# A change to a kernel

A Trainium2 kernel in Tile. Each change is traced through the code before it is run; then its result is given, and at the end why.

## The inputs

From the reference program:

~~~python
D_MODEL = 2048
BATCH = 1
SEQ = 256
DEPTH = 1
SSM_WIDTH = D_MODEL // 2
SSM_GROUP = 16
SSM_GROUPS = SSM_WIDTH // SSM_GROUP
SSM_STATE = 64
ATTN_WIDTH = D_MODEL - SSM_WIDTH
HEAD_DIM = 128
N_HEADS = ATTN_WIDTH // HEAD_DIM
DILATED_BRANCHES = ((128, 1), (512, 4), (2048, 16))
FFN_HIDDEN = ((8 * D_MODEL + 3 * 256 - 1) // (3 * 256)) * 256
IN_PROJ_WIDTH = SSM_WIDTH + 3 * ATTN_WIDTH
N_MOD = 6
DT_MIN = 1e-3
DT_MAX = 1e-1
NORM_EPS = 1e-6
MASK_VALUE = -1e30
DEPTH_2 = 2
GRID_W = 64
CTX_LEN = 256
ROPE_THETA = 10000.0
Q_BLOCK = 128
LN_EPS = 1e-6
RMS_EPS = 1e-6
A_HEADS = 8
A_Q_LORA = 768
A_KV_LORA = 512
A_NOPE = 128
A_ROPE = 64
A_V = 128
A_SCALE = (A_NOPE + A_ROPE) ** -0.5
B_HEADS = 8
B_KV_HEADS = 2
B_GROUP = B_HEADS // B_KV_HEADS
B_HEAD_DIM = 128
B_SCALE = B_HEAD_DIM ** -0.5
A_WIDTH = A_HEADS * A_V
B_WIDTH = B_HEADS * B_HEAD_DIM
ATTN_WIDTH_2 = A_WIDTH + B_WIDTH
C_EXPAND = 2
C_WIDTH = C_EXPAND * D_MODEL
C_GROUPS = 16
N_EVEN = (DEPTH_2 + 1) // 2
def setup_inputs(seed=0):
    out = dict(first_inputs(seed))
    for name, value in second_inputs(seed + 1).items():
        if name != "x":
            out[name + "_2"] = value
    return out
def setup_inputs(seed=0):
    import zlib
    import numpy as np
    out = dict(_drawn_inputs(seed))
    spreads = {}
    factors = {'norm1_w': 8.0,
     'ssm_a_re': 64.0,
     'ssm_a_im': 64.0,
     'ssm_log_dt': 64.0,
     'ssm_b_re': 64.0,
     'ssm_b_im': 64.0,
     'ssm_c_re': 64.0,
     'ssm_c_im': 64.0,
     'q_norm_w': 8.0,
     'k_norm_w': 8.0,
     'norm2_w': 8.0,
     'ctx_2': 8.0,
     'c_ctx_2': 5.682,
     'ada_b_2': 8.0,
     'ln_b_2': 4.135,
     'w_in_attn_2': 3.416,
     'wq_b_2': 8.0,
     'q_lora_norm_2': 8.0,
     'kv_lora_norm_2': 8.0,
     'wkv_b_2': 5.081,
     'q_norm_b_2': 24.734,
     'k_norm_b_2': 26.119,
     'w_out_attn_2': 3.517}
    for name, (base, spread) in spreads.items():
        noise = np.random.default_rng([zlib.crc32(name.encode()), seed]).standard_normal(out[name].shape)
        drawn = base * np.exp(spread * noise) if base else spread * noise
        out[name] = __import__('jax').numpy.asarray(drawn.astype(out[name].dtype))
    for name, factor in factors.items():
        out[name] = (out[name] * factor).astype(out[name].dtype)
    return out
~~~

## The kernel

This version passes the check below. Parts that the changes do not touch are left out, as marked.

~~~python
from contextlib import ExitStack
import concourse.bass as bass
import concourse.tile as tile
from concourse import mybir
from concourse._compat import with_exitstack
F32 = mybir.dt.float32
F32R = mybir.dt.float32r
I32 = mybir.dt.int32
AF = mybir.ActivationFunctionType
ALU = mybir.AluOpType
AX = mybir.AxisListType
PSUM = bass.MemoryType.PSUM
# ... lines 13 to 16 left out
ALPHA = 2.0 ** 0.5
# ... lines 18 to 30 left out
class Lane:
# ... lines 32 to 58 left out
    def finish(self):
        while not self.done:
            self._next()
@with_exitstack
def kernel_body(ctx: ExitStack, tc: tile.TileContext, A, out, stop=None, dump=None):
    nc = tc.nc
    V, S, G, PE, SY = nc.vector, nc.scalar, nc.gpsimd, nc.tensor, nc.sync
    const = ctx.enter_context(tc.tile_pool(name="const", bufs=1))
    wp = ctx.enter_context(tc.tile_pool(name="wp", bufs=1))
    sl = ctx.enter_context(tc.tile_pool(name="sl", bufs=1))
    wk = ctx.enter_context(tc.tile_pool(name="wk", bufs=1))
# ... lines 70 to 74 left out
    def uname(s):
        count[0] += 1
        return f"{s}_{count[0]}"
    def slab(shape, dt=F32):
        return sl.tile(shape, dt, name=uname("sl"), tag="sl", bufs=NSLAB)
    BUFS = {"wa": 3, "wb": 2, "wc": 2, "wd": 2}
    def w2(shape, tag="wa"):
        return (s2 if tag == "wd" else wk).tile(shape, F32, name=uname(tag), tag=tag, bufs=BUFS[tag])
    def small(shape, tag, dt=F32, bufs=3):
        return wk.tile(shape, dt, name=uname(tag), tag="st_" + tag + "_".join(map(str, shape)), bufs=bufs)
    def junk_tile():
        return wk.tile([128, 512], F32, name=uname("jk"), tag="jk", bufs=1)
    def ps_mm():
        return pp.tile([128, 512], F32, name=uname("mm"), tag="mm", bufs=4)
    def ps_tp():
        return pp.tile([128, 512], F32, name=uname("tp"), tag="tp", bufs=2)
    def ps_at():
        return pp.tile([128, 512], F32, name=uname("at"), tag="at", bufs=2)
    ident = const.tile([128, 128], F32)
# ... lines 94 to 96 left out
    def mm(o, l, r, start, stop):
        PE.matmul(o, l, r, start=start, stop=stop)
# ... lines 99 to 109 left out
    S.activation(out=condT[:, 0:16], in_=pc0[:, 0:16], func=AF.Silu)
# ... lines 111 to 115 left out
        V.tensor_scalar(out=w, in0=src, scalar1=float(scale), scalar2=EPS, op0=ALU.mult, op1=ALU.add)
        V.tensor_scalar(out=yi, in0=w.bitcast(I32), scalar1=1, scalar2=None, op0=ALU.logical_shift_right)
        V.tensor_scalar(out=yi, in0=yi, scalar1=-1, scalar2=0x5F3759DF, op0=ALU.mult, op1=ALU.add)
        V.tensor_scalar(out=w, in0=w, scalar1=-0.5, scalar2=None, op0=ALU.mult)
# ... lines 120 to 130 left out
    def split(src, hi, lo):
        S.copy(hi, src)
        V.tensor_sub(lo, src, hi.bitcast(F32))
    def transposes(src, n, nt, evac):
        cpb = 512 // (nt * 128)
        for c0 in range(0, n, cpb):
            m = min(cpb, n - c0)
            b = ps_tp()
            for c in range(m):
                for t in range(nt):
                    o = (c * nt + t) * 128
                    PE.transpose(b[:, o:o + 128], src(c0 + c, t), ident)
            evac(b[:, 0:m * nt * 128].rearrange("p (c n) -> p c n", c=m), c0, m)
    lanes = {}
# ... lines 145 to 149 left out
        raw = wp.tile([128, 2, 512], F32, name=uname("raw"), tag="raw", bufs=NRAW)
# ... lines 151 to 154 left out
        raw = wp.tile([128, 2, 512], F32, name=uname(tag), tag=tag, bufs=3)
# ... lines 156 to 158 left out
        raw = wp.tile([128, 2, 512], F32, name=uname("raw"), tag="raw", bufs=NRAW)
# ... lines 160 to 163 left out
        wh = wp.tile([128, 2, 512], F32R, name=uname("wh"), tag="wh", bufs=3)
# ... lines 165 to 168 left out
        ps = [ps_mm() for _ in range(2)]
# ... lines 170 to 178 left out
    def gemm(parts, W, r0, nk, c0, n, korder=None, stagger=0):
        ps = [ps_mm() for _ in parts]
        cols = c0 if isinstance(c0, list) else [(c0, n)]
        ks = korder or list(range(nk))
        held = []
# ... lines 184 to 198 left out
        return wp.tile([128, 1024], F32, name=uname("acc"), tag="acc", bufs=2)
    def ada_add(acc, raw, vec, kk, first=False):
# ... lines 201 to 226 left out
            raw = wp.tile([128, 2, 512], F32, name=uname("raw"), tag="raw", bufs=NRAW)
# ... lines 228 to 233 left out
    def to_cols(dsts, half, add, mul=None):
# ... lines 235 to 251 left out
    def ada_pe(W, bc, i, chunks, dst, add, mul=None):
# ... lines 253 to 276 left out
    g1, g2, gl, gf = [], [], [], []
# ... lines 278 to 282 left out
        def cols(dsts, add, mul=None):
# ... lines 284 to 296 left out
        for dsts, i, add in (((shl, shc), 0, 0.0), ((scl, scc), 1, 1.0)):
# ... lines 298 to 320 left out
    def modulate(act, xn, s_col, sh_col, ns, k0):
        cur = {}
        def evac(b, c0, m):
            if c0 == 0:
                cur["f"] = slab([128, 4, 256])
# ... lines 326 to 332 left out
    sp = b1.enter_context(tc.tile_pool(name="sp", bufs=1))
# ... lines 334 to 336 left out
    def load_x(src, t, h):
        xt = slab([128, 1024])
        SY.dma_start(xt, src[0, t * 128:(t + 1) * 128, h * 1024:(h + 1) * 1024])
        return xt
    uT = []
    def ssm():
        pool32 = []
        for _ in range(2):
            big = slab([32, 8, 128])
            pool32 += [big[:, i] for i in range(8)]
        s32 = pool32.pop
        are, aim = s32(), s32()
        SY.dma_start(are, A["ssm_a_re"][0].rearrange("(gg g2) n -> gg (g2 n)", g2=2))
        SY.dma_start(aim, A["ssm_a_im"][0].rearrange("(gg g2) n -> gg (g2 n)", g2=2))
        dtl = sp.tile([32, 2], F32, name=uname("dt"))
        SY.dma_start(dtl, A["ssm_log_dt"].rearrange("o (gg g2) -> (o gg) g2", g2=2))
        dt = sp.tile([32, 2], F32, name=uname("dt"))
        S.activation(out=dt, in_=dtl, func=AF.Exp)
# ... lines 355 to 366 left out
        for g in range(2):
            c = slice(64 * g, 64 * g + 64)
            V.tensor_scalar(out=mag[:, c], in0=are[:, c], scalar1=dt[:, g:g + 1], scalar2=None, op0=ALU.mult)
            V.tensor_scalar(out=ang[:, c], in0=aim[:, c], scalar1=dt[:, g:g + 1], scalar2=None, op0=ALU.mult)
        S.activation(out=mag, in_=mag, func=AF.Exp)
        trig = []
        BIG = 12582912.0
        for quarter in (0.25, 0.0):
            k = ts(ang, 1.0 / TWO_PI, ALU.mult, quarter, ALU.add)
            ts(k, BIG, ALU.add, o=k)
            ts(k, BIG, ALU.subtract, o=k)
# ... lines 378 to 385 left out
            trig.append(tt(r, mag, ALU.mult, o=r))
# ... lines 387 to 390 left out
        tt(den, t0, ALU.add, o=den)
        V.reciprocal(out=den, in_=den)
        nr = ts(abr, -1.0, ALU.add)
        zr = tt(nr, are, ALU.mult)
        tt(abi, aim, ALU.mult, o=t0)
        tt(zr, t0, ALU.add, o=zr)
        tt(zr, den, ALU.mult, o=zr)
        tt(nr, aim, ALU.mult, o=t0)
        zi = tt(abi, are, ALU.mult, o=nr)
        tt(zi, t0, ALU.subtract, o=zi)
        tt(zi, den, ALU.mult, o=zi)
        yield 1.5
        sm = sp.tile([128, 4, 32], F32, name="ssm_cols")
        b = ps_tp()
        for i, s in enumerate((abr, abi, zr, zi)):
            PE.transpose(b[:, i * 32:(i + 1) * 32], s, ident[0:32, 0:32])
# ... lines 407 to 410 left out
        def square(sr, si, dr, di):
            V.tensor_tensor(out=tmp[:, 0], in0=sr, in1=sr, op=ALU.mult)
            V.tensor_tensor(out=tmp[:, 1], in0=si, in1=si, op=ALU.mult)
            V.tensor_tensor(out=dr, in0=tmp[:, 0], in1=tmp[:, 1], op=ALU.subtract)
# ... lines 415 to 417 left out
        V.tensor_scalar(out=co[:, 1, 0], in0=co[:, 0, 1], scalar1=-1.0, scalar2=None, op0=ALU.mult)
# ... lines 419 to 421 left out
        def products(half):
            gs = slice(16 * half, 16 * half + 16)
            prt = [slab([128, 4, 256]) for _ in range(2)]
            pr = [prt[j // 4][:, j % 4] for j in range(8)]
            prs.append(pr)
            bre, bim = bb[:, half, 0], bb[:, half, 1]
            t1 = sp.tile([128, 256], F32, name=uname("ssm_t1"), tag="ssm_t1")
            def cmul(dr, di, ar, ai, br, bi):
# ... lines 430 to 433 left out
                V.tensor_tensor(out=dr, in0=dr, in1=t1, op=ALU.subtract)
# ... lines 435 to 442 left out
        def expand_b(half):
            bl = []
            for comp in range(2):
                ex = sp.tile([128, 16, 4, 2, 16], F32, name=uname("ssm_us"), tag="ssm_us", bufs=2)
                for j in range(4):
                    for g in range(2):
                        S.activation(out=ex[:, :, j, g], in_=prs[half][2 * j + comp].rearrange("p (g c) -> p g c", c=16),
                                     func=AF.Copy, scale=maskb[:, g:g + 1])
                bt = sp.tile([128, 16, 128], F32, name=uname("ssm_bl"), tag="ssm_bl", bufs=2)
                for q in range(4):
                    b = ps_tp()
                    for i in range(4):
                        PE.transpose(b[:, i * 128:(i + 1) * 128],
                                     ex[:, 4 * q + i].rearrange("p j g c -> p (j g c)"), ident)
                    S.copy(bt[:, 4 * q:4 * q + 4].rearrange("p g n -> p (g n)"), b)
                bl.append(bt)
                yield 0.5
            bls.append(bl)
        def expand_c(half):
            cl = []
            for comp in range(2):
                cx = w2([128, 4, 2, 64], "wb")
                for g in range(2):
                    S.activation(out=cx[:, :, g], in_=cn[:, comp, 4 * half:4 * half + 4], func=AF.Copy,
                                 scale=maskb[:, 2 + 2 * comp + g:3 + 2 * comp + g])
                ct = sp.tile([128, 4, 128], F32, name=uname("ssm_cl"), tag="ssm_cl", bufs=2)
                b = ps_tp()
                for kk in range(4):
                    PE.transpose(b[:, kk * 128:(kk + 1) * 128], cx[:, kk].rearrange("p g n -> p (g n)"), ident)
                S.copy(ct.rearrange("p k n -> p (k n)"), b)
                cl.append(ct)
                yield 0.5
            cls.append(cl)
        NT = 128
        def load(half, q):
            us = sp.tile([128, 16, NT], F32, name=uname("ssm_us"), tag="ssm_us", bufs=2)
            t0 = q * NT
            for j in range(4):
# ... lines 481 to 483 left out
                for i in range(4):
                    d = us[32 * j:32 * j + 32].rearrange("p (k i) n -> p i k n", i=4)[:, i]
                    copy = V.tensor_copy if half == q == 0 and i % 2 else S.copy
                    copy(d[:, :, z:NT], uT[half][32 * i:32 * i + 32, :, t0 + z - j:t0 + NT - j])
            return us
        def inputs(half, us):
            hq = sp.tile([128, 2, 16, NT], F32, name=uname("ssm_h"), tag="ssm_h", bufs=2)
            for comp in range(2):
                for g4 in range(4):
                    b = ps_at()
                    for g in range(4):
                        mm(b[:, g * NT:(g + 1) * NT], bls[half][comp][:, 4 * g4 + g], us[:, 4 * g4 + g], True, True)
                    S.copy(hq[:, comp, 4 * g4:4 * g4 + 4].rearrange("p g n -> p (g n)"), b)
            return hq
        def scan(half, q, hq, prev):
            cof = co[:, :, :, 16 * half:16 * half + 16]
            for m in range(NT // 4):
                cur = hq[:, :, :, 4 * m:4 * m + 4]
                for c in range(2):
                    tq = sp.tile([128, 2, 16, 4], F32, name=uname("ssm_tq"), tag="ssm_tq", bufs=2)
# ... lines 504 to 509 left out
        def outputs(half, q, hq):
            b = ps_at()
            for kk in range(4):
                for i in range(4):
                    for comp in range(2):
                        mm(b[32 * i:32 * i + 32, kk * NT:(kk + 1) * NT], cls[half][comp][:, kk, 32 * i:32 * i + 32],
                           hq[:, comp, 4 * kk + i], comp == 0, comp == 1)
            for kk in range(4):
                y_ = uT[half][:, kk, q * NT:(q + 1) * NT]
                V.scalar_tensor_tensor(out=y_, in0=y_, scalar=colv[:, C_D + 4 * half + kk:C_D + 4 * half + kk + 1],
# ... lines 520 to 526 left out
        for n, (half, q) in enumerate(runs):
            if q == 0:
                prev = sp.tile([128, 2, 16, 4], F32, name=uname("ssm_car"), tag="ssm_car")
                G.memset(prev, 0.0)
            else:
                car = sp.tile([128, 2, 16, 4], F32, name=uname("ssm_car"), tag="ssm_car")
# ... lines 533 to 541 left out
            prev = yield from scan(half, q, hq, prev)
            if q == 0:
                yield from expand_c(half)
            outputs(half, q, hq)
# ... lines 546 to 549 left out
    def ada_tiles(g, i, dst):
# ... lines 551 to 553 left out
        acc = (w2([128, 512]) if i else ada_acc())[:, 0:n]
        c0 = i * D + k0 * 128
        for r in range(0, ND, m):
            raw = wp.tile([128, m, n], F32, name=uname("raw"), tag="raw", bufs=NRAW)
            SY.dma_start(raw, w_ada[r * 128:(r + m) * 128, c0:c0 + n].rearrange("(k p) n -> p k n", p=128))
# ... lines 559 to 563 left out
        V.tensor_tensor(out=o, in0=b[:, 0:k1 - k0], in1=bcol[:, i * ND + k0:i * ND + k1], op=ALU.add)
# ... lines 565 to 572 left out
    def u_tiles(g):
        k0, k1 = groups[g]
        for k2 in range(k0, k1, 2):
            for n in range(2):
                raw = full_tile(w_in[k2 * 128:(k2 + 2) * 128, n * 512:(n + 1) * 512], 512)
                for k in range(k2, k2 + 2):
                    for t in range(2):
                        mm(ups[n][t], xT[k // 4][:, k % 4, t * 128:(t + 1) * 128], raw[:, k % 2], k == 0, k == ND - 1)
                yield
    def qkv_tiles(n, g0, g1, bank):
        k0, k1 = groups[g0][0], groups[g1 - 1][1]
        o = [bank() for _ in range(2)]
        for k2 in range(k0, k1, 2):
            raw = full_tile(w_in[k2 * 128:(k2 + 2) * 128, 1024 + n * 512:1024 + (n + 1) * 512], 512)
            for k in range(k2, k2 + 2):
                for t in range(2):
                    mm(o[t], xT[k // 4][:, k % 4, t * 128:(t + 1) * 128], raw[:, k % 2], k == k0, k == k1 - 1)
            yield
        if g0 == 0:
            qkv[n] = slab([128, 2, 512])
# ... lines 593 to 598 left out
    def in_tiles(g):
        yield from u_tiles(g)
        for n in SIDE[g]:
            yield from qkv_tiles(n, g, g + 1, ps_at)
    def turns(*gens):
        first, others = gens[0], list(gens[1:])
        for _ in first:
# ... lines 606 to 608 left out
        for g in others:
            for _ in g:
# ... lines 611 to 622 left out
    V.tensor_reduce(out=s1, in_=ss, axis=AX.X, op=ALU.add)
# ... lines 624 to 626 left out
    rd = w2([128, 2, 128], "wc")
    for t in range(2):
        S.activation(out=rd[:, t], in_=ident, func=AF.Copy, scale=r[:, t:t + 1])
    for c0 in range(0, ND, 2):
        b = ps_tp()
        for c in range(2):
            for t in range(2):
                o = (c * 2 + t) * 128
                k = c0 + c
                mm(b[:, o:o + 128], xs[t][k // 8][:, (k % 8) * 128:(k % 8 + 1) * 128], rd[:, t], True, True)
        if c0 % 4 == 0:
            xT.append(slab([128, 4, 256]))
        S.copy(xT[-1][:, c0 % 4:c0 % 4 + 2], b.rearrange("p (c n) -> p c n", c=2))
    for _ in first:
        pass
    bb = slab([128, 2, 2, 256])
    cn = slab([128, 2, 8, 64])
    def params():
        rows = w2([128, 512], "wb")
# ... lines 646 to 655 left out
        ):
            SY.dma_start(rows[r0:r0 + n, 0:128], src)
            yield
        SY.dma_start(rows[0:96, 128:256], A["ada_b_2"].rearrange("o (r p) -> (o r) p", p=128))
        yield
        pcol = ps_tp()
        PE.transpose(pcol[:, 0:128], rows[:, 0:128], ident)
        PE.transpose(pcol[:, 128:256], rows[:, 128:256], ident)
        S.copy(colv[:, C_N2:NCOL], pcol[:, C_N2:NCOL])
        S.copy(bcol[:, 96:192], pcol[:, 128:224])
        S.activation(out=condT[:, 16:48], in_=pcol[:, 16:48], func=AF.Silu)
        S.mul(qsc, pcol[:, C_QN:C_QN + 1], float(128.0 ** -0.5))
        SY.dma_start(maskb, A["k_mask"])
        for i, n in enumerate(("re", "im")):
            for half in range(2):
                SY.dma_start(bb[:, half, i].rearrange("p (g c) -> p g c", c=16),
                             A["ssm_b_" + n][0, 32 * half:32 * half + 32].rearrange("(gg g2) n c -> (g2 n) gg c", g2=2))
            SY.dma_start(cn[:, i], A["ssm_c_" + n][0].rearrange("(kk g) c n -> (g c) kk n", g=8))
            yield
        SY.dma_start(negd, A["k_negd"])
        SY.dma_start(cnt, A["k_cnt"])
    lanes["ssm"] = Lane(ssm())
    rate["ssm"] = 0.0
    lanes["ssm"].hold = "prep"
    ups = [[ps_mm() for _ in range(2)] for _ in range(2)]
# ... lines 681 to 683 left out
    rate["ada"] = T["ada0"]
    for g in range(2, len(groups)):
        turns(ada_group(g), in_tiles(g - 1))
    lanes["ssm"].until("prep")
    lanes["ssm"].hold = None
    rate["ssm"] = 0.0
    turns(in_tiles(len(groups) - 1))
    uT += [slab([128, 4, 256]) for _ in range(2)]
    yT = uT
    for nt in range(2):
        ust = [w2([128, 512]) for _ in range(2)]
# ... lines 695 to 699 left out
    rate["ada"] = T["ada"]
    rate["ssm"] = T["ssm"]
    lanes["ssm"].advance(0.01)
    def rest(n):
        done = sum(n in SIDE[g] for g in range(len(groups)))
        for _ in qkv_tiles(n, done, len(groups), ps_mm):
            tick()
    def normed(i, nt):
# ... lines 708 to 719 left out
        o = slab([128, 4, 256])
# ... lines 721 to 725 left out
    def scores(hd, qT, kT):
        qt, kt = qT[:, hd % 4], kT[:, hd % 4]
        b = ps_tp()
        mm(b[:, 0:256], qt[:, 128:256], kt, True, True)
        mm(b[:, 256:384], qt[:, 0:128], kt[:, 0:128], True, True)
        s = w2([128, 384], "wb")
        V.scalar_tensor_tensor(out=s, in0=negd, scalar=float(2.0 ** -(hd + 1)), in1=b[:, 0:384],
                               op0=ALU.mult, op1=ALU.add)
        nm = small([128, 2], "nm2")
        V.tensor_reduce(out=nm[:, 0:1], in_=s[:, 0:256], axis=AX.X, op=ALU.max, negate=True)
        V.tensor_reduce(out=nm[:, 1:2], in_=s[:, 256:384], axis=AX.X, op=ALU.max, negate=True)
        ls = small([128, 2], "ls2")
        for j, c in ((0, slice(0, 256)), (1, slice(256, 384))):
# ... lines 739 to 742 left out
        V.reciprocal(out=rl, in_=ls)
        for j, c in ((0, slice(0, 256)), (1, slice(256, 384))):
            S.activation(out=s[:, c], in_=s[:, c], func=AF.Copy, scale=rl[:, j:j + 1])
        return s
    def values(hd, s):
        vt = [qkv[4 + hd // 4][:, t, (hd % 4) * 128:(hd % 4 + 1) * 128] for t in range(2)]
        pb = ps_tp()
        PE.transpose(pb[:, 0:128], s[:, 256:384], ident)
        PE.transpose(pb[:, 128:256], s[:, 0:128], ident)
        PE.transpose(pb[:, 256:384], s[:, 128:256], ident)
        pT = w2([128, 384], "wc")
        S.copy(pT, pb[:, 0:384])
        ob = ps_tp()
        mm(ob[:, 0:256], vt[0], pT[:, 0:256], True, False)
        mm(ob[:, 128:256], vt[1], pT[:, 256:384], False, True)
        if hd % 4 == 0:
            ya.append(slab([128, 4, 256]))
        S.copy(ya[-1][:, hd % 4], ob[:, 0:256])
    by_pe = {p_: 4 - T["pe"] + i for i, p_ in enumerate(T["pe_at"])}
    def step(p_):
        if p_ in by_pe:
            for _ in ada_pe(w_ada, 0, 4, [by_pe[p_]], sc2, 1.0, C_N2):
                tick()
    for nt in range(2):
# ... lines 767 to 782 left out
    x = [slab([128, 1024]) for _ in range(4)]
    xq = lambda t, nt: x[nt][:, t * 512:(t + 1) * 512]
    rq = lambda g, nt: g[nt // 2][:, (nt % 2) * 512:(nt % 2 + 1) * 512]
    for nt in range(4):
        ps = gemm_full(ya, w_out[1024:2048], nt * 512, 512, 8)
# ... lines 788 to 791 left out
    lanes["ssm"].finish()
    rate["ada"] = T["ada2"]
    ysp, z = Act(4), Act(4)
    for i in range(2):
        S.activation(out=yT[i], in_=yT[i], func=AF.Gelu_apprx_tanh)
        if not T["glu"]:
            add_split(ysp, yT[i], slab)
    if dump:
        dump("ygelu", yT[0].rearrange("p k n -> p (k n)"))
    for nt in range(2):
# ... lines 802 to 805 left out
        sg = [w2([128, 512]) for _ in range(2)]
        for t in range(2):
            S.activation(out=sg[t], in_=ps[t], func=AF.Sigmoid)
        zt = slab([128, 4, 256])
        def ev_z(b, c0, m):
            V.tensor_tensor(out=zt[:, c0:c0 + m], in0=b, in1=yT[nt][:, c0:c0 + m], op=ALU.mult)
        transposes(lambda c, t: sg[t][:, c * 128:(c + 1) * 128], 4, 2, ev_z)
        if T["wos"]:
            z.hi_t.append(zt)
        else:
            add_split(z, zt, slab)
    lanes["ada"].until("g1")
    ssq = [small([128, 4], "ssq") for _ in range(2)]
    xn = []
    for nt in range(4):
        ps = gemm([(z, 0), (z, 1)], w_out, 0, 8, nt * 512, 512, stagger=3 * (nt == 3))
        for t in range(2):
            m_ = xq(t, nt)
            xin = w2([128, 512])
            SY.dma_start(xin, A["x"][0, t * 128:(t + 1) * 128, nt * 512:(nt + 1) * 512])
            V.tensor_tensor(out=m_, in0=ps[t], in1=m_, op=ALU.add)
            V.tensor_tensor(out=m_, in0=m_, in1=rq(g1, nt), op=ALU.mult)
            V.tensor_tensor(out=m_, in0=m_, in1=xin, op=ALU.add)
            junk = junk_tile()
            S.activation(out=junk, in_=xq(t, nt), func=AF.Square, accum_out=ssq[t][:, nt:nt + 1])
            if nt == 3:
                s1 = small([128, 1], "s1")
                V.tensor_reduce(out=s1, in_=ssq[t], axis=AX.X, op=ALU.add)
                r = rsqrt(s1, 1.0 / D, [128, 1])
                o = [slab([128, 1024]) for _ in range(2)]
# ... lines 836 to 841 left out
                xn.append(o)
    lanes["ada"].until("m2")
    del lanes["ssm"]
# ... lines 845 to 847 left out
    if stop == "x1":
        SY.dma_start(out[0, 0:128, 0:1024], x[0])
        return
    b2 = ExitStack()
    s2 = b2.enter_context(tc.tile_pool(name="s2", bufs=1))
    NS2 = 17
    def slab2(shape, dt=F32):
        return s2.tile(shape, dt, name=uname("s2"), tag="s2", bufs=NS2)
    def scaled(xv, t, r, sub, dst=None):
        o = dst or [slab([128, 1024]) for _ in range(2)]
        for nt in range(4):
            d, i = o[nt // 2][:, (nt % 2) * 512:(nt % 2 + 1) * 512], xv(t, nt)
            V.tensor_scalar(out=d, in0=i, scalar1=sub, scalar2=r, op0=ALU.subtract, op1=ALU.mult)
        return o
    def ln_apply(xv, stats, dst=None):
        o = []
        for t in range(2):
# ... lines 865 to 867 left out
            o.append(scaled(xv, t, r, mv[:, 0:1], dst and dst[t]))
        return o
    def bstats(xv):
        res = []
        for t in range(2):
            s_ = wk.tile([128, 4, 6], F32, name=uname("bst"), tag="bst", bufs=6)
            for nt in range(4):
                V.bn_stats(out=s_[:, nt], in_=xv(t, nt))
            res.append(s_)
        return res
    h2 = modulated(lambda c, t: xn[t][c // 8][:, (c % 8) * 128:(c % 8 + 1) * 128], sc2, sh2, slab2)
    def context(act):
# ... lines 880 to 882 left out
        for t in range(2):
            st = wk.tile([128, 4, 6], F32, name=uname("bst"), tag="bst", bufs=6)
# ... lines 885 to 893 left out
        for c in range(0, ND, 4):
            modulate(act, lambda c, t: cx[t][c // 8][:, (c % 8) * 128:(c % 8 + 1) * 128], scc, shc, slab2, c)
            yield 3.0
    rate["ada"] = 0.5
    wg, wu, wd = A["w_ffn_gate"][0], A["w_ffn_up"][0], A["w_ffn_down"][0]
    base = 0
    for np_, parts in enumerate((6, 5)):
        gT = Act(4)
        for j in range(base, base + parts):
            ps = gemm([(h2, 0), (h2, 1)], wg, 0, ND, j * 512, 512)
            sg = [w2([128, 512]) for _ in range(2)]
            for t in range(2):
                S.activation(out=sg[t], in_=ps[t], func=AF.Silu)
            ps = gemm([(h2, 0), (h2, 1)], wu, 0, ND, j * 512, 512)
            for t in range(2):
                V.tensor_tensor(out=sg[t], in0=sg[t], in1=ps[t], op=ALU.mult)
            ns = slab2 if j - base < 4 else slab
            gh, gl_ = ns([128, 4, 256], F32R), ns([128, 4, 256], F32R)
            gT.hi_t.append(gh)
            gT.lo_t.append(gl_)
# ... lines 914 to 916 left out
            transposes(lambda c, t: sg[t][:, c * 128:(c + 1) * 128], 4, 2, ev_g)
        if np_ == 0:
            lanes["ada"].until("g2")
        last = np_ == 1
        if last:
            lanes["ada"].until("ml")
            hc = Act(4)
            lanes["cx"] = Lane(context(hc))
            rate["cx"] = T["cx"]
        st = [wk.tile([128, 4, 6], F32, name=uname("bst"), tag="bst", bufs=6) for _ in range(2)]
        for nt in range(4):
            ps = gemm([(gT, 0), (gT, 1)], wd, base * 512, parts * 4, nt * 512, 512)
            for t in range(2):
                tmp = w2([128, 512], "wb")
# ... lines 931 to 937 left out
    if stop == "x2":
        SY.dma_start(out[0, 0:128, 0:1024], x[0])
# ... lines 940 to 942 left out
    lanes["cx"].finish()
    hl = modulated(lambda c, t: xn[t][c // 8][:, (c % 8) * 128:(c % 8 + 1) * 128], scl, shl, slab2)
    wi = A["w_in_attn_2"][0]
    lat, both_ = [(hl, 0), (hl, 1)], [(hc, 0), (hc, 1)]
    ckv = [slab([128, 2, 512]) for _ in range(2)]
    kvb = [slab([128, 2, 512]) for _ in range(2)]
    kpe = s2.tile([128, 4, 2, 64], F32, name="kpe")
    def keys(i, parts):
        ps = gemm(parts, wi, 0, ND, 768, 512)
        for t in range(2):
            S.copy(ckv[i][:, t], ps[t])
        ps = gemm(parts, wi, 0, ND, [(1280, 64), (2368, 256)], 320)
        for t in range(2):
            S.copy(kpe[:, 2 * i + t, 0], ps[t][:, 0:64])
            S.copy(kvb[i][:, t, 0:256], ps[t][:, 64:320])
        ps = gemm(parts, wi, 0, ND, 2624, 256)
# ... lines 959 to 963 left out
    qb = [slab([128, 1024]) for _ in range(2)]
    for nt in range(2):
        ps = gemm(two, wi, 0, ND, 1344 + nt * 512, 512)
        for t in range(2):
            S.copy(qb[t][:, nt * 512:(nt + 1) * 512], ps[t])
    cq = [slab([128, 768]) for _ in range(2)]
    for c0, n in ((0, 512), (512, 256)):
        ps = gemm(two, wi, 0, ND, c0, n)
        for t in range(2):
            S.copy(cq[t][:, c0:c0 + n], ps[t][:, 0:n])
    ropa = s2.tile([128, 2, 2, 32], F32, name="ropa")
    ropb = s2.tile([128, 2, 2, 64], F32, name="ropb")
    SY.dma_start(ropa, A["k_ropa"])
    SY.dma_start(ropb, A["k_ropb"])
    nr = s2.tile([128, 2, 128], F32, name="nr")
    qnr, knr = nr[:, 0], nr[:, 1]
    SY.dma_start(qnr, A["q_norm_b_2"].to_broadcast([128, 128]))
    SY.dma_start(knr, A["k_norm_b_2"].to_broadcast([128, 128]))
    def rope(view, tab, t, nh, nf):
# ... lines 983 to 985 left out
        co_, si_ = bc(tab[:, t, 0]), bc(tab[:, t, 1])
        t1, t2 = (w2([128, nh, nf], "wc") for _ in range(2))
        V.tensor_tensor(out=t1, in0=x1, in1=si_, op=ALU.mult)
        V.tensor_tensor(out=t2, in0=x2, in1=si_, op=ALU.mult)
        V.tensor_tensor(out=x1, in0=x1, in1=co_, op=ALU.mult)
        V.tensor_tensor(out=x2, in0=x2, in1=co_, op=ALU.mult)
        V.tensor_tensor(out=x1, in0=x1, in1=t2, op=ALU.subtract)
        V.tensor_tensor(out=x2, in0=x2, in1=t1, op=ALU.add)
# ... lines 994 to 996 left out
        for i, c0 in enumerate(range(0, n, w)):
# ... lines 998 to 1005 left out
        V.tensor_scalar(out=src, in0=src, scalar1=rsqrt(s1, 1.0 / n, [128, 1]), scalar2=None, op0=ALU.mult)
    def scaled_act(act, dst_h, dst_l, b, c, col):
        S.activation(out=dst_h, in_=b, func=AF.Copy, scale=col)
        V.scalar_tensor_tensor(out=dst_l, in0=b, scalar=col, in1=dst_h.bitcast(F32), op0=ALU.mult, op1=ALU.subtract)
# ... lines 1010 to 1020 left out
    kbT = slab2([128, 2, 512])
    qbT = [slab2([128, 4, 256]) for _ in range(2)]
    def prep():
        for t in range(4):
            head_norm(kb_head(t), 2, knr)
            yield 1.0
            if t >= 2:
                rope(kb_head(t), ropb, t - 2, 2, 64)
                rope(kpe[:, t, 0:1], ropa, t - 2, 1, 32)
                yield 1.0
            V.tensor_copy(kpe[:, t, 1], kpe[:, t, 0])
# ... lines 1032 to 1055 left out
    def gate(nt):
        ps = gemm(two, wi, 0, ND, 2880 + nt * 512, 512)
        sg = [w2([128, 512]) for _ in range(2)]
        for t in range(2):
            S.activation(out=sg[t], in_=ps[t], func=AF.Silu)
        g = gaT[nt] = slab([128, 4, 256])
        def ev_ga(b, c0, m):
            S.copy(g[:, c0:c0 + m], b)
        transposes(lambda c, t: sg[t][:, c * 128:(c + 1) * 128], 4, 2, ev_ga)
    def probs(score, scale, t, tag):
        b = ps_at()
        score(b, t)
        nm = small([128, 1], "nm")
        V.tensor_reduce(out=nm, in_=b, axis=AX.X, op=ALU.max)
        V.tensor_scalar(out=nm, in0=nm, scalar1=-float(scale), scalar2=None, op0=ALU.mult)
        p = w2([128, 512], tag)
        ls = small([128, 1], "ls")
        S.activation(out=p, in_=b, func=AF.Exp, scale=float(scale), bias=nm, accum_out=ls)
        V.reciprocal(out=ls, in_=ls)
        V.tensor_scalar(out=p, in0=p, scalar1=ls, scalar2=None, op0=ALU.mult)
        return p
    def weighted(hd, ps_, vt):
        if hd % 4 == 0:
            ymh[hd // 4] = slab2([128, 4, 256], F32R)
            yml[hd // 4] = slab2([128, 4, 256], F32R)
        pT = []
        for t in range(2):
            pb = ps_tp()
            for k in range(4):
                PE.transpose(pb[:, k * 128:(k + 1) * 128], ps_[t][:, k * 128:(k + 1) * 128], ident)
            pT.append(w2([128, 512], "wc"))
            S.copy(pT[t], pb)
        ob = ps_tp()
        for t in range(2):
            for k in range(4):
                mm(ob[:, t * 128:(t + 1) * 128], vt(k), pT[t][:, k * 128:(k + 1) * 128], k == 0, k == 3)
        yf = w2([128, 256])
        V.tensor_tensor(out=yf, in0=ob[:, 0:256], in1=gaT[hd // 4][:, hd % 4], op=ALU.mult)
        split(yf, ymh[hd // 4][:, hd % 4], yml[hd // 4][:, hd % 4])
    def score_b(hd):
        def f(b, t):
            mm(b, qbT[hd // 4][:, hd % 4, t * 128:(t + 1) * 128], kbT[:, hd // 4], True, True)
        return f, lambda k: kvb[k // 2][:, k % 2, 256 + 128 * (hd // 4):384 + 128 * (hd // 4)], B_SCALE
    def score_a(hd):
        def f(b, t):
            q_ = slice(t * 128, (t + 1) * 128)
            mm(b, qnT[hd // 4][:, hd % 4, q_], knT[hd // 2][:, hd % 2], True, False)
            r_ = slice(64 * (hd % 2), 64 * (hd % 2) + 64)
            mm(b, qpT[r_, hd // 2, q_], kpT[r_], False, True)
# ... lines 1105 to 1111 left out
    def latent():
        for i in range(2):
            ckT.hi_t.append(slab2([128, 2, 512], F32R))
            ckT.lo_t.append(slab2([128, 2, 512], F32R))
# ... lines 1116 to 1119 left out
        for i, n in ((0, 4), (1, 2)):
            cqT.hi_t.append(slab2([128, n, 256], F32R))
            cqT.lo_t.append(slab2([128, n, 256], F32R))
# ... lines 1123 to 1128 left out
        kp = slab2([128, 512])
        bk = ps_tp()
        for t in range(4):
            PE.transpose(bk[:, t * 128:(t + 1) * 128], kpe[:, t].rearrange("p a f -> p (a f)"), ident)
# ... lines 1133 to 1138 left out
    def latent_kv(nt):
        ps = gemm(tok4, wkv, 0, 4, nt * 512, 512)
        knT[nt] = slab2([128, 2, 512])
        stg = [w2([128, 2, 256]) for _ in range(2)]
# ... lines 1143 to 1149 left out
    def latent_q(nt):
        ps = gemm(tok2, wq, 0, 6, nt * 384, 384)
        stg = []
        for t in range(2):
            s_ = w2([128, 384])
# ... lines 1155 to 1159 left out
            stg.append(s_)
        if nt % 2 == 0:
            qnT[nt // 2] = slab2([128, 4, 256])
# ... lines 1163 to 1168 left out
    def heads(*hs):
        for hd in hs:
            f, vt, scale = score_b(hd - 8) if hd >= 8 else score_a(hd)
            p = []
            for t in range(2):
                p.append(probs(f, scale, t, "wb" if hd % 2 else "wd"))
                yield 1.0
            flush()
            pending.append((hd, p, vt))
            yield 1.0
    lanes["at"] = Lane(prep())
    rate["at"] = T["prep"]
    gate(2)
    gate(3)
    lanes["at"].finish()
    lanes["at"] = Lane(heads(*range(8, 16)))
    rate["at"] = T["hb"]
# ... lines 1186 to 1188 left out
    va = [slab([128, 8, 128]) for _ in range(4)]
    for nt in range(4):
        latent_kv(nt)
    lanes["at"].finish()
    flush()
    lanes["ada"].hold = None
    qpT = slab2([128, 4, 256])
    rate["at"] = T["ha"]
    for nt in range(4):
        latent_q(nt)
        if nt:
            lanes["at"].finish()
        lanes["at"] = Lane(heads(2 * nt, 2 * nt + 1))
    lanes["at"].finish()
    flush()
    def norm_rows(i):
        res = []
        for src in (A["ln_g_2"], A["ln_b_2"]):
            r = [slab([128, 1024]) for _ in range(2)]
            for h in range(2):
                SY.dma_start(r[h], src[i:i + 1, h * 1024:(h + 1) * 1024].to_broadcast([128, 1024]))
            res.append(r)
        return res
    def residual(ps, nt, t, grow, stats, scale=ALPHA):
        tmp = w2([128, 512], "wb")
        V.tensor_tensor(out=tmp, in0=ps[t], in1=rq(grow, nt), op=ALU.mult)
        if scale == 1.0:
            V.tensor_tensor(out=xq(t, nt), in0=xq(t, nt), in1=tmp, op=ALU.add)
        else:
            V.scalar_tensor_tensor(out=xq(t, nt), in0=xq(t, nt), scalar=scale, in1=tmp, op0=ALU.mult, op1=ALU.add)
        if stats:
            V.bn_stats(out=stats[t][:, nt], in_=xq(t, nt))
    def post_norm(t, stats, rows_, after=None):
        lg, lb = rows_
        mv = small([128, 2], "mv")
        V.bn_aggr(out=mv, in_=stats[t])
        r = rsqrt(mv[:, 1:2], 1.0, [128, 1])
        sm = small([128, 4], "sm")
        for nt in range(4):
            v = xq(t, nt)
            V.scalar_tensor_tensor(out=v, in0=v, scalar=mv[:, 0:1], in1=rq(lg, nt), op0=ALU.subtract, op1=ALU.mult)
        for nt in range(4):
            v = xq(t, nt)
            V.scalar_tensor_tensor(out=v, in0=v, scalar=r, in1=rq(lb, nt), op0=ALU.mult, op1=ALU.add,
                                   accum_out=sm[:, nt:nt + 1])
            if after:
                after(t, nt)
        return sm
    def ln_sums(t, sm):
        m = small([128, 2], "lnm")
        V.tensor_reduce(out=m[:, 0:1], in_=sm, axis=AX.X, op=ALU.add)
        V.tensor_scalar(out=m[:, 0:1], in0=m[:, 0:1], scalar1=-1.0 / D, scalar2=None, op0=ALU.mult)
        sq = small([128, 4], "lnq")
        for nt in range(4):
            junk = junk_tile()
            S.activation(out=junk, in_=xq(t, nt), func=AF.Square, bias=m[:, 0:1], accum_out=sq[:, nt:nt + 1])
        v = small([128, 1], "lnv")
        V.tensor_reduce(out=v, in_=sq, axis=AX.X, op=ALU.add)
        r = rsqrt(v, 1.0 / D, [128, 1])
        V.tensor_tensor(out=m[:, 1:2], in0=m[:, 0:1], in1=r, op=ALU.mult)
        o = [slab([128, 1024]) for _ in range(2)]
        for nt in range(4):
            S.activation(out=o[nt // 2][:, (nt % 2) * 512:(nt % 2 + 1) * 512], in_=xq(t, nt), func=AF.Identity,
                         scale=r, bias=m[:, 1:2])
        return o
    ym.hi_t, ym.lo_t = ymh, yml
    lanes["ada"].until("gl")
    rows0 = norm_rows(0)
    st = [wk.tile([128, 4, 6], F32, name=uname("bst"), tag="bst", bufs=6) for _ in range(2)]
    bst1 = wk.tile([128, 4, 6], F32, name=uname("bst"), tag="bst", bufs=6)
    for nt in range(4):
        if nt == 3:
            lanes["ada"].until("mf")
            lanes["ada"].hold = "mf"
        ps = gemm([(ym, 0), (ym, 1)], A["w_out_attn_2"][0], 0, ND, nt * 512, 512,
                  korder=list(range(8, 16)) + list(range(8)), stagger=3 * (nt == 3))
        for t in range(2):
            residual(ps, nt, t, gl, st)
            if nt == 3 and t == 0:
                xn = [ln_sums(0, post_norm(0, st, rows0))]
    post_norm(1, st, rows0, lambda t, nt: V.bn_stats(out=bst1[:, nt], in_=xq(t, nt)))
    mv = small([128, 2], "mv")
    V.bn_aggr(out=mv, in_=bst1)
    xn.append(scaled(xq, 1, rsqrt(mv[:, 1:2], 1.0, [128, 1]), mv[:, 0:1]))
    lanes["ada"].hold = None
    lanes["ada"].debt = -6.0
    if dump:
        dump("x3", x[0])
    if stop == "x3":
        SY.dma_start(out[0, 0:128, 0:1024], x[0])
# ... lines 1279 to 1340 stand in the diff
        for nt in range(4):
            ps = gemm([(yf_, 0), (yf_, 1)], wof, half * 2048, ND, nt * 512, 512, stagger=3 * (last and nt == 3))
            for t in range(2):
                if not last:
                    S.copy(part[nt][:, t], ps[t])
                    continue
                residual(ps, nt, t, gf, st, 1.0)
                if nt == 3:
                    post_norm(t, st, rows1, emit)
    b2.close()
_INS = ["x", "c", "w_ada", "b_ada", "norm1_w", "w_in", "ssm_a_re", "ssm_a_im", "ssm_log_dt", "ssm_b_re",
        "ssm_b_im", "ssm_c_re", "ssm_c_im", "ssm_d", "ssm_w_glu", "q_norm_w", "k_norm_w", "w_out", "norm2_w",
        "w_ffn_gate", "w_ffn_up", "w_ffn_down", "c_2", "ctx_2", "c_ctx_2", "ada_w_2", "ada_b_2", "ln_g_2",
        "ln_b_2", "w_in_attn_2", "wq_b_2", "q_lora_norm_2", "kv_lora_norm_2", "wkv_b_2", "q_norm_b_2",
        "k_norm_b_2", "w_out_attn_2", "w_in_fourier_2", "w_out_fourier_2"]
_OUTS = [((1, 256, 2048), "float32")]
def _constants():
    import numpy as np
    p = np.arange(128)
    c = {"k_ident": np.eye(128), "k_ones": np.ones((128, 128))}
    d1 = 128 + p[:, None] - np.arange(256)[None, :]
    d0 = p[:, None] - p[None, :]
    d = np.concatenate([d1, d0], axis=1)
    n = ((d >= 0) & (d <= 128)).astype(int) + ((d >= 0) & (d % 4 == 0)) + ((d >= 0) & (d % 16 == 0))
    c["k_cnt"] = n
    c["k_negd"] = np.where(n > 0, -d.astype(np.float64), -1e33)
    mb = np.stack([p // 64 == 0, p // 64 == 1], 1).astype(np.float64)
    mc = np.stack([p // 16 % 2 == 0, p // 16 % 2 == 1], 1).astype(np.float64)
    c["k_mask"] = np.concatenate([mb, mc, -mc], axis=1)
    f32 = np.float32
    tok = np.arange(256)
    r, col = (tok // 64).astype(f32), (tok % 64).astype(f32)
    for name, nf in (("k_ropa", 16), ("k_ropb", 32)):
        inv = np.power(f32(10000.0), -np.arange(nf, dtype=f32) / f32(nf)).astype(f32)
        ang = np.concatenate([r[:, None] * inv, col[:, None] * inv], axis=-1)
        t = np.stack([np.cos(ang), np.sin(ang)], 1)
# ... lines 1377 to 1385 stand in the diff
    import concourse.tile as _tile
    from concourse import mybir as _mybir
    from concourse.bass_utils import run_bass_kernel_spmd as _run
    nc = _bacc.Bacc("TRN2", target_bir_lowering=False, num_devices=1)
# ... lines 1390 to 1395 stand in the diff
    shape, dtype = _OUTS[0]
    o = nc.dram_tensor("out_0_dram", shape, _mybir.dt.from_np(_np.dtype(dtype)), kind="ExternalOutput").ap()
    with _tile.TileContext(nc) as tc:
        kernel_body(tc, args, o)
    r = _run(nc, [arrays], core_ids=[0])
    return r.results[0]["out_0_dram"]
~~~

## The check

Each version is built for the chip and then run in the instruction-level simulator with its race detector on. The run must end, and the outputs must be finite and agree with the reference within bounds. A version can fail by a data race, a semaphore race, a deadlock, NaN or inf, wrong values, a read of memory that it has not written, or a refusal by the build. The simulator fills memory that was never written with NaN and refuses most reads of bytes that still belong to an earlier tile. Tile gives a tile its slot at its first write; tiles of one tag take their slots in the order in which the code first writes them, while other ready work may be reordered; a deadlock over slots is found when the kernel is built.

## Change 1, to the kernel above

~~~diff
--- before.py
+++ after.py
@@ -1279,62 +1279,89 @@
         b2.close()
         return
     hf_ = modulated(lambda c, t: xn[t][c // 8][:, (c % 8) * 128:(c % 8 + 1) * 128], scf, shf, slab2)
-    dfa, dfb = slab2([128, 2, 2, 256]), kpe.rearrange("p a b c -> p (a b c)").rearrange("p (a b) -> p a b", a=2)
-    SY.dma_start(dfa, A["k_dft"][:, 0:2])
-    SY.dma_start(dfb, A["k_dft"][:, 2])
-    dft = [dfa[:, 0], dfa[:, 1], dfb]
+    dfh, dfl = (slab2([128, 4, 256], F32R) for _ in range(2))
+    for i in range(2):
+        tab = w2([128, 2, 256], "wc")
+        SY.dma_start(tab, A["k_dft"][:, i])
+        split(tab, dfh[:, 2 * i:2 * i + 2], dfl[:, 2 * i:2 * i + 2])
+    alt = s2.tile([128, 1], F32R, name="alt")
+    altf = s2.tile([128, 1], F32, name="altf")
+    SY.dma_start(altf, A["k_alt"])
+    S.copy(alt, altf)
     wf, wof = A["w_in_fourier_2"][0], A["w_out_fourier_2"][0]
     two = [(hf_, 0), (hf_, 1)]
     rows1 = None
     def emit(t, nt):
         SY.dma_start(out[0, t * 128:(t + 1) * 128, nt * 512:(nt + 1) * 512], xq(t, nt))
     for half in range(2):
+        if half:
+            lanes["ada"].finish()
+            for nt in range(4):
+                for t in range(2):
+                    residual([part[nt][:, i] for i in range(2)], nt, t, gf, None)
         yf_ = Act(4)
         for nt in range(4):
             col = half * 2048 + nt * 512
             ps = gemm(two, wf, 0, ND, col, 512)
-            us_ = [w2([128, 512]) for _ in range(2)]
+            uh = [wk.tile([128, 512], F32R, name=uname("wa"), tag="wa", bufs=BUFS["wa"]) for _ in range(2)]
+            ul = [wk.tile([128, 512], F32R, name=uname("wc"), tag="wc", bufs=BUFS["wc"]) for _ in range(2)]
             for t in range(2):
-                S.copy(us_[t], ps[t])
+                split(ps[t], uh[t], ul[t])
             ps = gemm(two, wf, 0, ND, 4096 + col, 512)
             sg = [w2([128, 512], "wb") for _ in range(2)]
             for t in range(2):
                 S.activation(out=sg[t], in_=ps[t], func=AF.Silu)
-            gt = slab([128, 4, 256])
-            def ev_gf(b, c0, m):
-                S.copy(gt[:, c0:c0 + m], b)
-            transposes(lambda c, t: sg[t][:, c * 128:(c + 1) * 128], 4, 2, ev_gf)
+            ath, atl = slab([128, 2, 512], F32R), slab([128, 2, 512], F32R)
+            for dc in range(2):
+                b = ps_at()
+                for grp in range(2):
+                    o = b[:, grp * 256:(grp + 1) * 256]
+                    c_ = slice(grp * 256 + dc * 128, grp * 256 + dc * 128 + 128)
+                    for t in range(2):
+                        mm(o, uh[t][:, c_], dfh[:, t], t == 0, False)
+                        mm(o, uh[t][:, c_], dfl[:, t], False, False)
+                        mm(o, ul[t][:, c_], dfh[:, t], False, t == 1)
+                b2_ = b.rearrange("p (g n) -> p g n", g=2)
+                for n0, n1, o0, o1 in ((0, 129, 0, 258), (129, 256, 258, 512)):
+                    h, l = (a[:, dc, o0:o1].rearrange("p (g n) -> p g n", g=2) for a in (ath, atl))
+                    split(b2_[:, :, n0:n1], h, l)
+            gate_t = []
+            for c0 in range(0, 4, 2):
+                b = ps_tp()
+                for c in range(2):
+                    for t in range(2):
+                        PE.transpose(b[:, (2 * c + t) * 128:(2 * c + t + 1) * 128],
+                                     sg[t][:, (c0 + c) * 128:(c0 + c + 1) * 128], ident)
+                gate_t.append(b.rearrange("p (m n) -> p m n", m=2))
+            b, b128 = ps_at(), ps_at()
+            for o, i, c_ in ((b[:, 0:258], 0, slice(0, 258)), (b[:, 258:512], 1, slice(258, 512))):
+                for dc in range(2):
+                    h, l = (a[:, 2 + dc, i * 128:(i + 1) * 128] for a in (dfh, dfl))
+                    mm(o, h, ath[:, dc, c_], dc == 0, False)
+                    mm(o, l, ath[:, dc, c_], False, False)
+                    mm(o, h, atl[:, dc, c_], False, dc == 1)
+            for dc in range(2):
+                mm(b128[0:1, 0:258], alt, ath[:, dc, 0:258], dc == 0, False)
+                mm(b128[0:1, 0:258], alt, atl[:, dc, 0:258], False, dc == 1)
+            pc = w2([128, 2, 129])
+            S.copy(pc, b[:, 0:258].rearrange("p (g n) -> p g n", g=2))
+            q_ = b[:, 258:512].rearrange("p (g n) -> p g n", g=2)
             yy = slab([128, 4, 256])
-            for grp in range(2):
-                at = w2([128, 2, 256], "wc")
-                b = ps_at()
-                for dc in range(2):
-                    for t in range(2):
-                        c_ = grp * 256 + dc * 128
-                        mm(b[:, dc * 256:(dc + 1) * 256], us_[t][:, c_:c_ + 128], dft[0][:, t], t == 0, t == 1)
-                S.copy(at.rearrange("p a n -> p (a n)"), b)
-                for mc in range(2):
-                    b = ps_at()
-                    m_ = slice(mc * 128, (mc + 1) * 128)
-                    for dc in range(2):
-                        mm(b[:, 0:129], dft[1][:, dc, m_], at[:, dc, 0:129], dc == 0, dc == 1)
-                    for dc in range(2):
-                        mm(b[:, 256:383], dft[2][:, dc, m_], at[:, dc, 129:256], dc == 0, dc == 1)
-                    pc = w2([128, 129])
-                    S.copy(pc, b[:, 0:129])
-                    y_ = yy[:, 2 * grp + mc]
-                    V.tensor_tensor(out=y_[:, 1:128], in0=pc[:, 1:128], in1=b[:, 256:383], op=ALU.subtract)
-                    V.tensor_tensor(out=y_[:, 255:128:-1], in0=pc[:, 1:128], in1=b[:, 256:383], op=ALU.add)
-                    S.copy(y_[:, 0:256:128], pc[:, 0:129:128])
-            V.tensor_tensor(out=yy, in0=yy, in1=gt, op=ALU.mult)
+            y4 = yy.rearrange("p (g m) n -> p g m n", g=2)
+            V.tensor_tensor(out=y4[:, :, 0, 1:128], in0=pc[:, :, 1:128], in1=q_, op=ALU.subtract)
+            V.tensor_tensor(out=y4[:, :, 1, 1:128], in0=pc[:, :, 1:128], in1=q_, op=ALU.add)
+            r_ = b128[0:1, 0:258].rearrange("p (g n) -> p g n", g=2)
+            for m in range(2):
+                S.copy(y4[:, :, m, 0:256:128], pc[:, :, 0:129:128])
+                S.copy(y4[:, :, m, 255:128:-1], y4[:, :, 1 - m, 1:128])
+            S.copy(y4[0:1, :, 1, 0:129], r_)
+            S.copy(y4[0:1, :, 1, 255:128:-1], r_[:, :, 1:128])
+            for g_ in range(2):
+                V.tensor_tensor(out=y4[:, g_], in0=y4[:, g_], in1=gate_t[g_], op=ALU.mult)
             add_split(yf_, yy, slab2)
         last = half == 1
         if last:
-            lanes["ada"].finish()
             rows1 = norm_rows(1)
-            for nt in range(4):
-                for t in range(2):
-                    residual([part[nt][:, i] for i in range(2)], nt, t, gf, None)
             st = [wk.tile([128, 4, 6], F32, name=uname("bst"), tag="bst", bufs=6) for _ in range(2)]
         else:
             part = [slab([128, 2, 512]) for _ in range(4)]
@@ -1377,9 +1404,18 @@
         c[name] = t.reshape(2, 128, 2, 2 * nf).transpose(1, 0, 2, 3)
     w = 2 * np.pi * (np.outer(tok, tok) % 256) / 256
     cos, sin = np.cos(w) / 16, np.sin(w) / 16
-    k = np.stack([np.concatenate([cos[:, 0:129], sin[:, 1:128]], 1), cos, sin])
-    c["k_dft"] = k.reshape(3, 2, 128, 256).transpose(2, 0, 1, 3)
+    k = np.stack([np.concatenate([cos[:, 0:129], sin[:, 1:128]], 1), np.concatenate([cos[:, 0:128], sin[:, 0:128]], 1)])
+    k = k.reshape(2, 2, 128, 256)
+    c["k_dft"] = k.transpose(2, 0, 1, 3)
+    c["k_alt"] = cos[0:128, 128:129]
     return {a: np.ascontiguousarray(b, dtype=np.float32) for a, b in c.items()}
+def _mirrored(ins):
+    import numpy as np
+    m = np.concatenate([np.arange(129), np.arange(255, 128, -1)])
+    ch = (np.arange(16)[:, None] * 256 + m).reshape(-1)
+    w = ins["w_in_fourier_2"]
+    return {"w_in_fourier_2": np.ascontiguousarray(np.concatenate([w[:, :, :4096], w[:, :, 4096:][:, :, ch]], axis=2)),
+            "w_out_fourier_2": np.ascontiguousarray(ins["w_out_fourier_2"][:, ch])}
 def kernel(**inputs):
     import numpy as _np
     import concourse.bacc as _bacc
@@ -1390,6 +1426,7 @@
     arrays, args = {}, {}
     named = {k: _np.ascontiguousarray(inputs[k]) for k in _INS}
     named.update(_constants())
+    named.update(_mirrored(named))
     for name, a in named.items():
         arrays[f"in_{name}_dram"] = a
         args[name] = nc.dram_tensor(f"in_{name}_dram", a.shape, _mybir.dt.from_np(a.dtype), kind="ExternalInput").ap()
~~~

### Trace

1. Hunks, in the diff's order.
- Tables: `dfa` (one `slab2`) plus the reuse of `kpe` become `dfh, dfl`, two `slab2` tiles (tag "s2"). They are staged through `tab` (tag "wc") and `split`. `alt` and `altf` are new [128,1] tiles in pool s2.
- Loop head: `lanes["ada"].finish()` and the eight `residual` calls on `part` move to the start of half 1.
- U side: `us_` (tag "wa") becomes `uh` (2 × "wa") and `ul` (2 × "wc"), both F32R.
- Gate: `gt` (a slab) becomes `gate_t`, two "tp" banks read in place.
- DFT: `ath`, `atl` (slabs), "at" banks, `b128`, `pc` as [128,2,129] on "wa", and mirror copies into `yy`.
- Host: `k_dft` has two tables, `k_alt` is new, and `_mirrored` permutes the weights.

2. Table values. `k.reshape(2,2,128,256).transpose(2,0,1,3)` is [128,2,2,256]. `A["k_dft"][:, i]` is [128,2,256], which matches `tab`. dfh rows 0:2 hold cos(0..128) | sin(1..127), and rows 2:4 hold cos(0..127) | sin(0..127). `k_alt` is cos(πp)/16. Row block 1 is p+128 with the same parity, so one column serves both `dc` values. The values are sound.

3. Does the mirror give the right rows? Chunk 1 of a group holds channel 128 at p=0 and 256-p for p≥1, as `m` in `_mirrored` says. For n in 1..127, chunk 0 is P-Q and chunk 1 is P+Q. Columns 255..129 of one chunk take columns 1..127 of the other. Row 0 of chunk 1 is then overwritten from `r_`: 129 values, then 127 reversed. Columns 0 and 128 come from `pc`. Every element of `yy` is written before the gate multiply. The same permutation is applied to the gate columns of `w_in_fourier_2` and to the rows of `w_out_fourier_2`, so the contraction is unchanged.

4. PSUM banks and accumulation. The first-stage `b` runs group 0 (columns 0:256) to its stop, then group 1; a second start clears only bits, not data. The same holds for 0:258 and 258:512. `b128` has its own bank, and 258 fp32 fit in 2 KiB. The "at" tag has two slots: two first-stage banks are evacuated by `split`, then `b` and `b128` take them. `gate_t` takes both "tp" slots, and no `gemm` or tick stands between its transposes and the multiply. On the printed lines this closes.

5. Operands. `V.tensor_sub(lo, src, hi.bitcast(F32))` has one PSUM input. The subtract takes `pc` (SBUF) and `q_` (PSUM). The multiply takes `y4` (SBUF) and `gate_t` (PSUM). The GpSimd engine is not used. Matmuls pair F32R with F32R. `alt` is a one-column stationary operand writing one partition at start 0; the Trainium skill does not give a minimum column count for it.

6. Tags "wa", "wb", "wc". Per trip "wa" holds two `uh` and one `pc`, which is 3 of 3. The next `uh[0]` takes a slot whose last readers are first-stage matmuls already issued. "wc" holds `ul` 2 of 2, across the second gemm. Could the ada lane want "wc" during those ticks? Its body is left out, so nothing is concluded.

7. Moved residuals. `part` is written by the `S.copy` calls at the end of half 0 and read at the start of half 1. `gf` is read after `lanes["ada"].finish()`, which moved along. `norm_rows(1)` still precedes the last gemm. The four `part` slabs are released earlier than before, which offsets the one extra slab per trip (`ath`, `atl`, `yy` against `gt`, `yy`).

8. Tag "s2" in pool s2: `NS2 = 17`, and the diff does not alter it. How many are live in half 0?
- `hf_`: `modulated(..., slab2)` over 2048 channels of 256 tokens. A [128,4,256] tile covers 4 of 16 chunks, so there are 4 hi and 4 lo, 8 in all. The body that allocates them is left out, but visible users of the type pair them: `gh, gl_`, `ymh`/`yml`, `ckT.hi_t`/`lo_t`.
- `dfh`, `dfl`: 2.
- `yf_`: `add_split(yf_, yy, slab2)` once per nt, hi and lo, four trips, 8 in all.

The sum is 18. The old code needed 8 + 1 + 8 = 17, exactly `NS2`, which explains why `dfb` was squeezed into `kpe`. The FFN check agrees: h2 at 8 plus `slab2 if j - base < 4`, 4 × 2 = 8, is 16.

9. By hand for half 0. After tables and `hf_`: 10 slots. After nt=0: 12; nt=1: 14; nt=2: 16; nt=3: hi takes the 17th and lo needs an 18th. Can any of the 17 be freed first?
- `yf_` tiles are read by `gemm([(yf_, 0), (yf_, 1)], wof, 0, ...)`, whose full ND range includes the missing lo.
- `hf_` is read by `gemm(two, ...)` in every trip of half 1, the last at nt=3.
- `dfh` and `dfl` are read by the DFT of half 1, nt=3.

Could half 1 run ahead to release `hf_`? Its `ps_mm` tiles come after those of the stalled wof gemm in the "mm" tag. Its own `yf_` tiles come after the missing lo in "s2". Tiles of a tag are first written in code order, so neither can pass. The lo write waits for half 1, and half 1 waits for the lo write.

10. Would older tiles be the escape? `hl`, `ckT`, `ymh` and the rest have their last reads before `hf_`; they free slots but do not raise 17. The cycle does not depend on them. In half 1 the count would be kinder, since `hf_` dies before the last `add_split`, but half 0 stalls first.

11. Weighing. Values, PSUM use and operands hold on the printed lines. The slot count of "s2" is one short in half 0, on every schedule, provided `add_split` and `modulate` allocate hi and lo as the visible pairs do. The forecast is a slot deadlock found when the kernel is built. What remains against it is the unseen allocation bodies.

Verdict before the run: it deadlocks (chance of passing: 17 in 100).

### Result

The version deadlocked.

~~~text
DeadlockException: Deadlock detected!
Tile s2_3696_17130 (needed by I-17132, InstTensorTensor from kernel.py::133) is waiting for a slot of tag 's2' of pool 's2' (bufs=17); all of that tag's slots are held by s2_3376_15462, s2_3377_15463, s2_3381_15481, s2_3382_15482, s2_3386_15500, s2_3387_15501, s2_3391_15519, s2_3392_15520, s2_3393_15523, s2_3394_15524, s2_3467_15924, s2_3468_15925, s2_3545_16333, s2_3546_16334, s2_3625_16744, s2_3626_16745, s2_3695_17129.
Tile wh_3751_17415 (needed by I-17417, InstTensorCopy from kernel.py::132) is waiting for a slot of tag 'wh' of pool 'wp' (bufs=3); all of that tag's slots are held by wh_3722_17249, wh_3725_17267, wh_3748_17397.
Tile raw_3767_17507 (needed by I-17508, InstDMACopy from kernel.py::162) is waiting for a slot of tag 'raw' of pool 'wp' (bufs=5); all of that tag's slots are held by raw_3750_17413, raw_3755_17435, raw_3758_17453, raw_3761_17471, raw_3764_17489.
If the tiles on a line above must be live at the same time, raise bufs= for their tag or give some of them another tag.
  line 1435, in kernel: with _tile.TileContext(nc) as tc:
~~~

## Trying a fix

Steps 8 and 9 found this. `s2_3696` is the lo tile of the fourth `add_split`; the 17 holders are eight of `hf_` (`s2_3376` to `s2_3392`), `dfh` and `dfl` (`s2_3393`, `s2_3394`), and seven of `yf_`, ending in `s2_3695`.

~~~diff
--- before.py
+++ after.py
@@ -1359,5 +1359,5 @@
             for g_ in range(2):
                 V.tensor_tensor(out=y4[:, g_], in0=y4[:, g_], in1=gate_t[g_], op=ALU.mult)
-            add_split(yf_, yy, slab2)
+            add_split(yf_, yy, slab2 if nt < 3 else slab)
         last = half == 1
         if last:
~~~

"s2" then peaks at 8 + 2 + 6 = 16 of 17. The fourth pair takes two slots of tag "sl", beside x, `gf` and `yy`, and later `part` or `rows1`: about 12 if `gf` is two slabs. `NSLAB` is left out, but attention needs more slabs at once. No pool grows. The ordering of half 1, and the one-column `alt` matmul, races and values in the simulator, were not reached by the failed build and remain the risk. Chance of passing: 75 in 100.

The patched version passed the check.

The run confirms that the build now orders every instruction and that the outputs pass in the simulator; no chip run was made. The patch cures the fault, adds no wait by hand and keeps the whole change. It gives up two "sl" slots for the fourth pair in each half. That attention needs more slabs rests on left-out lines. `NS2` at 18 is another place, if the space allows, untested.

## Why change 1 failed

The deciding rules are in the check and the message: live tiles of a tag may not exceed its `bufs`, and tiles of one tag are first written in code order, so half 1 cannot run ahead to free a slot. Before the change, one table tile in "s2" and the third table in `kpe` kept the total at `NS2`, with nothing spare.

On a chip. The build stops while the instructions are being ordered, so no program exists and nothing reaches a chip.

The trace in hindsight. Steps 8, 9 and 10 decided it, and they hold: the need in half 0 is one above `NS2`, and no older tile or later pass can supply the slot.

Step 8 rested on the left-out bodies of `modulate` and `add_split`, inferred from visible hi/lo pairs; the paired tile names in the message agree with that. Step 6 left open whether the ada lane wants "wc", and step 5 rested on a one-column `alt` being accepted. The patched version keeps both, so neither trips the check.

To carry over. When a change moves tables or splits them into hi and lo tiles under a fixed-`bufs` tag, add up, at each first write of a tile of that tag, that tile and every earlier one that is still to be read, including those a later loop pass still reads.
